# A change to a kernel

A Trainium2 kernel in Tile. Each change is traced through the code before it is run; then its result is given, and at the end why.

## The inputs

From the reference program:

~~~python
D_MODEL = 1024
BATCH = 1
SEQ = 1024
DEPTH = 2
GRID_W = 64
CTX_LEN = 256
N_MIXERS = 2
N_ATTN_LAYERS = (DEPTH + N_MIXERS - 1) // N_MIXERS
N_LRU_LAYERS = DEPTH // N_MIXERS
HEAD_DIM = 64
N_HEADS = D_MODEL // HEAD_DIM
N_KV_HEADS = 4
GQA_GROUP = N_HEADS // N_KV_HEADS
WINDOW = 128
BLOCK = 128
ROPE_BASE = 10000.0
D_RNN = 1280
LRU_BLOCK_W = 256
N_LRU_BLOCKS = D_RNN // LRU_BLOCK_W
CONV_W = 4
CONV_LEFT = 2
LRU_C = 8.0
D_FF = 4 * D_MODEL
N_MOD = 6
EPS = 1e-6
NEG_INF = -1e30
kernel_name = 'hybrid_swa_rglru_diffusion_block'
_drawn_inputs = setup_inputs
def setup_inputs(seed: int = 0) -> dict:
    key = jax.random.key(seed)
    ks = jax.random.split(key, 24)
    f32 = jnp.float32
    nrm = lambda k, shape, s: jax.random.normal(k, shape, f32) * s
    nqkv = (N_HEADS + 2 * N_KV_HEADS) * HEAD_DIM
    u = jax.random.uniform(ks[20], (N_LRU_LAYERS, 2, D_RNN), f32, 0.9, 0.999)
    s = u ** (1.0 / LRU_C)
    lam = jnp.log(s) - jnp.log1p(-s)
    return {
        'x': nrm(ks[0], (BATCH, SEQ, D_MODEL), 1.0),
        'c': nrm(ks[1], (BATCH, D_MODEL), 1.0),
        'ctx': nrm(ks[2], (BATCH, CTX_LEN, D_MODEL), 1.0),
        'c_ctx': nrm(ks[3], (D_MODEL,), 1.0),
        'ada_w': nrm(ks[4], (DEPTH, D_MODEL, N_MOD * D_MODEL), 0.5 * D_MODEL ** -0.5),
        'ada_b': nrm(ks[5], (DEPTH, N_MOD * D_MODEL), 0.01),
        'norm_g': 1.0 + nrm(ks[6], (DEPTH, 4, D_MODEL), 0.05),
        'mlp_w1': nrm(ks[7], (DEPTH, D_MODEL, D_FF), D_MODEL ** -0.5),
        'mlp_w2': nrm(ks[8], (DEPTH, D_FF, D_MODEL), D_FF ** -0.5),
        'attn_w_qkv': nrm(ks[9], (N_ATTN_LAYERS, D_MODEL, nqkv), D_MODEL ** -0.5),
        'attn_w_o': nrm(ks[10], (N_ATTN_LAYERS, N_HEADS * HEAD_DIM, D_MODEL), (N_HEADS * HEAD_DIM) ** -0.5),
        'attn_sink': nrm(ks[11], (N_ATTN_LAYERS, N_HEADS), 0.5),
        'lru_w_in': nrm(ks[12], (N_LRU_LAYERS, D_MODEL, 2 * D_RNN), D_MODEL ** -0.5),
        'lru_conv_w': nrm(ks[13], (N_LRU_LAYERS, CONV_W, D_RNN), CONV_W ** -0.5),
        'lru_conv_b': nrm(ks[14], (N_LRU_LAYERS, D_RNN), 0.01),
        'lru_w_a': nrm(ks[15], (N_LRU_LAYERS, 2, N_LRU_BLOCKS, LRU_BLOCK_W, LRU_BLOCK_W), LRU_BLOCK_W ** -0.5),
        'lru_b_a': nrm(ks[16], (N_LRU_LAYERS, 2, D_RNN), 0.01),
        'lru_w_i': nrm(ks[17], (N_LRU_LAYERS, 2, N_LRU_BLOCKS, LRU_BLOCK_W, LRU_BLOCK_W), LRU_BLOCK_W ** -0.5),
        'lru_b_i': nrm(ks[18], (N_LRU_LAYERS, 2, D_RNN), 0.01),
        'lru_lam': lam,
        'lru_w_out': nrm(ks[19], (N_LRU_LAYERS, D_RNN, D_MODEL), D_RNN ** -0.5),
    }
def setup_inputs(seed=0):
    import zlib
    import numpy as np
    out = dict(_drawn_inputs(seed))
    spreads = {}
    factors = {'attn_sink': 8.0, 'lru_conv_b': 8.0, 'lru_w_a': 3.07, 'lru_b_a': 200.0, 'lru_b_i': 64.0}
    for name, (base, spread) in spreads.items():
        noise = np.random.default_rng([zlib.crc32(name.encode()), seed]).standard_normal(out[name].shape)
        drawn = base * np.exp(spread * noise) if base else spread * noise
        out[name] = __import__('jax').numpy.asarray(drawn.astype(out[name].dtype))
    for name, factor in factors.items():
        out[name] = (out[name] * factor).astype(out[name].dtype)
    return out
~~~

## The kernel

This version passes the check below. Parts that the changes do not touch are left out, as marked.

~~~python
import math
from contextlib import ExitStack
import numpy as np
import concourse.bass as bass
from concourse import mybir
F32 = mybir.dt.float32
F32R = mybir.dt.float32r
BF16 = mybir.dt.bfloat16
AF = mybir.ActivationFunctionType
ALU = mybir.AluOpType
AX = mybir.AxisListType
PSUM = bass.MemoryType.PSUM
DRAM = bass.MemoryType.DRAM
P = 128
D = 1024
KT = 8
NX = 8
NC = 2
NT = NX + NC
NFF = 32
NR = 10
NB = 5
EPS = 1e-6
NEG = -1e30
GROUPS = ((0, 4), (4, 4), (8, 2))
SMALL = dict(ada_b=96, norm_g=64, conv=50, gate_b=40, lam=20, sink=16)
RAW0 = 6
XB = 10
KV0 = 4
WLO = ("DVE", "DVE")
# ... lines 31 to 36 stand in the diff
        self.start = start
        self.free = {s: [(0.0, "DMA", q) for q, m in (n if isinstance(n, list) else [(None, n)]) for _ in range(m)]
# ... lines 39 to 48 stand in the diff
        return self.add(order, [table[e] for e in order], key, fn, deps, take, free, tab)
    def when(self, deps, free, ns=0):
        return self.add("DMA", ns, -1e9, lambda *a: None, deps, free=free)
    def hold(self, cls, pool=None):
        i = next(i for i, f in enumerate(self.free[cls]) if f[2] is pool)
        h = ("held", len(self.got))
        self.got[h] = [(cls, self.free[cls].pop(i)[2])]
        return h
    def order(self):
        ops = self.ops
        users = [[] for _ in ops]
        wait = [len(o[3]) for o in ops]
        for i, o in enumerate(ops):
# ... lines 62 to 66 left out
        free = self.free
        tab = None
        bus = 0.0
# ... lines 70 to 73 left out
        at = []
        eps = self.keys["eps"]
# ... lines 76 to 87 left out
        while len(at) < len(ops):
            best = None
            for e, c in open_.items():
                ts = []
                for i in c:
# ... lines 93 to 99 left out
                    ts.append((t, i))
                if not ts:
                    continue
                lim = min(ts)[0] + eps.get(e, 0)
                k, t, i = min((ops[i][1] + (pen if ops[i][6] not in (None, tab) else 0), t, i) for t, i in ts if t <= lim)
                if best is None or t < best[0]:
                    best = t, i, e
            if best is None:
                raise RuntimeError("plan is stuck: " + str([(ops[i][0], ops[i][1], ops[i][4]) for c in open_.values() for i in c]))
            t, i, eng = best
            opts, key, fn, deps, take, fr, tb, _ = ops[i]
            for e, ns in opts:
# ... lines 112 to 119 stand in the diff
                f += 1283
            if eng != "DMA":
                end[eng] = f
            for x in fr:
                s, q = (x, None) if isinstance(x, str) else self.got[x[0]][x[1]]
                free[s].append((f, eng, q))
                free[s].sort(key=lambda x: x[0])
            at.append((t, i, eng, f))
            for u in users[i]:
                ready[u].append((f, eng))
                wait[u] -= 1
                if not wait[u]:
                    for e, ns in ops[u][0]:
# ... lines 133 to 137 left out
    def emit(self, tc):
        nc = tc.nc
        eng = {"ACT": nc.scalar, "DVE": nc.vector, "Pool": nc.gpsimd}
        self.at = sorted(self.order())
        with tc.manual_schedule(engines=set(self.ENG.values())):
            for t, i, e, f in self.at:
                arg = [eng[e]] if self.ops[i][7] else []
                self.ops[i][2](*arg, *[q for s, q in self.got[i] if q is not None])
# ... lines 146 to 152 left out
class Turns:
    def __init__(self, pools):
        self.pools = list(pools)
    def tile(self, *a, **kw):
        self.pools.append(self.pools.pop(0))
        return self.pools[-1].tile(*a, **kw)
# ... lines 159 to 168 stand in the diff
        self.filler = iter(())
        self.nid = 0
# ... lines 171 to 179 left out
    def raw(self, src, pool=None, tag="raw"):
        t = (pool or self.rawp).tile([P, 1024], F32, tag=tag, name=self.name("raw"))
        self.nc.sync.dma_start(out=t, in_=src)
        return t
    def wunit(self, src, pool=None, tag="w", hi="act", lo="dve"):
# ... lines 185 to 191 left out
        eng = nc.vector if lo == "dve" else nc.gpsimd
        eng.tensor_tensor(out=hl[:, 1], in0=t, in1=hl[:, 0].bitcast(F32), op=ALU.subtract)
        return hl
    def copy(self, e, out, x):
        (e.copy if e is self.nc.scalar else e.tensor_copy)(out=out, in_=x)
    def mm3(self, o, lh, ll, rh, rl, start, stop, on=False):
# ... lines 198 to 211 left out
    def hgen_k(self, k, g, xn, l, s, hp=None, lo="pool", full="dve"):
        nc = self.nc
        t0, n = GROUPS[g]
        T = n * P
        st = 1 if g == 2 else 0
        ph = self.trp.tile([P, 512], F32, tag="tr", name=self.name("ph"))
# ... lines 218 to 228 left out
        eng = nc.gpsimd if lo == "pool" else nc.vector
        eng.tensor_tensor(out=h[:, 1], in0=f[:, :T], in1=h[:, 0].bitcast(F32), op=ALU.subtract)
        return h
    def ada_tile(self, l, s, ft, streams, raw, junk):
        nc = self.nc
        for st in range(streams):
            last = st == streams - 1
# ... lines 236 to 250 left out
        for st in range(2):
# ... lines 252 to 269 left out
        for st in range(streams):
            pt = self.trp.tile([P, 512], F32, tag="tr", name=self.name("gt"))
# ... lines 272 to 284 left out
    def residuals(self, ts, proj, ys, G, xs, put, norm):
        nc = self.nc
        ts = list(ts)
        E = mybir.EngineType
# ... lines 289 to 308 left out
    def normed(self, x, dst, eng="pool"):
# ... lines 310 to 318 left out
    def run(self):
        tc, nc, A = self.tc, self.nc, self.A
        with ExitStack() as es:
# ... lines 322 to 324 left out
            self.sm = en(tc.tile_pool(name="sm", bufs=8))
            self.rawp = en(tc.tile_pool(name="rawp", bufs=3))
            self.wp = en(tc.tile_pool(name="wp", bufs=4))
            self.trp = en(tc.tile_pool(name="trp", bufs=2, space=PSUM))
# ... lines 329 to 363 left out
            self.attention_layer()
            if self.stop == "attn":
# ... lines 366 to 372 stand in the diff
        pool = lambda name, bufs: e.enter_context(self.tc.tile_pool(name=name, bufs=bufs, reuse_waits="tile"))
        self.yp = Places(pool("yp", 10), "y")
# ... lines 375 to 408 left out
    def project(self, e1, e, wox):
        tc, nc, A, Z = self.tc, self.nc, self.A, self.KEYS0
# ... lines 411 to 416 left out
        self.mm = en(tc.tile_pool(name="mm1", bufs=n["mm"], space=PSUM))
# ... lines 418 to 420 left out
        B = {}
        p = Plan(n, Z, start=dict(Q=2600.0, DVE=2600.0))
        LOAD = 1456
        self.srow = [srp.tile([P, D], F32, tag="sr", name=self.name("srow")) for st in range(2)]
# ... lines 425 to 442 left out
        for st in range(2):
# ... lines 444 to 476 left out
        mod, ada = {}, []
# ... lines 478 to 482 left out
        def row(raw, out, st, s, ft, l=0):
# ... lines 484 to 524 left out
                    e.tensor_tensor(out=W[c][j][:, 1], in0=z["raw"], in1=W[c][j][:, 0].bitcast(F32), op=ALU.subtract)
# ... lines 526 to 529 left out
        h, hop, trans = {}, {}, []
# ... lines 531 to 538 left out
        for g in range(3):
            t0, m = GROUPS[g]
            T = m * P
# ... lines 542 to 567 left out
        tab = {}
# ... lines 569 to 682 left out
    def attention(self, e, wox, h, W, tail):
        tc, nc, A = self.tc, self.nc, self.A
# ... lines 685 to 712 left out
        T = 0.0
        oT = {}
        G = {}
# ... lines 716 to 722 left out
    def plan_kv(self, p, h, W, t, key, pool, cls, rope, wdeps, hdeps, done=False, tabs=(), alts=False, defer=False):
# ... lines 724 to 743 left out
            z["tr"] = self.trp.tile([P, 512], F32, tag="tr", name=self.name("pk"))
            for g in range(4):
                nc.tensor.transpose(z["tr"][:, g * P:(g + 1) * P], z["kf"][:, 512 + g * P:512 + (g + 1) * P], self.ident)
        V = lambda i: self.V[:, t, :, i]
        last = None
# ... lines 749 to 752 left out
            k = p.any(PAIR(256), "Pool DVE" if alts else "Pool", key(12), lambda e: e.tensor_tensor(
                out=z["kf"][:, 0:256], in0=z["t"][0], in1=z["t"][1], op=ALU.add), [a], free=[cls])
# ... lines 755 to 757 left out
        v = p.add("DVE", 335, key(12), lambda: nc.vector.tensor_tensor(
            out=V(1), in0=z["v3"], in1=V(0).bitcast(F32), op=ALU.subtract), [v, a], free=["mm"])
        k = p.any(COPY(256), "ACT DVE" if alts else "ACT", key(13), lambda e: self.copy(e, z["khl"][:, :, 0], z["k3"]), [k])
        k = p.add("DVE", 335, key(13), lambda: nc.vector.tensor_tensor(
            out=z["khl"][:, :, 1], in0=z["k3"], in1=z["khl"][:, :, 0].bitcast(F32), op=ALU.subtract), [k])
# ... lines 763 to 788 left out
    def plan_unit(self, p, b, g, T, d, kv):
        nc, Z = self.nc, p.keys
        mm = nc.tensor.matmul
        z = {"P": {}, "pt": {}}
        lo, hi, keys = self.attn_keys(b)
# ... lines 794 to 796 left out
        V = [kv[t][1] for t in keys if t in kv]
# ... lines 798 to 800 left out
            sc = self.sm.tile([P, 16], F32, tag="sc", name=self.name("sc"))
            z["sc"] = [sc[:, 4 * i:4 * i + 4] for i in range(4)]
        def tq():
            z["tr"] = self.trp.tile([P, 512], F32, tag="tr", name=self.name("tq"))
            for j in range(4):
                nc.tensor.transpose(z["tr"][:, j * P:(j + 1) * P], z["q"][:, j * P:(j + 1) * P], self.ident)
# ... lines 807 to 811 left out
        def scores(j):
            S = self.sp.tile([P, 1024], F32, tag="S", name=self.name("S"))
# ... lines 814 to 824 left out
        def top(j):
            nmx, negm, l, es = z["sc"]
            nc.vector.tensor_reduce(out=nmx[:, j:j + 1], in_=z["S", j][:, 256:256 + n], op=ALU.max, axis=AX.X, negate=True)
            nc.vector.scalar_tensor_tensor(out=negm[:, j:j + 1], in0=nmx[:, j:j + 1], scalar=0.125,
                                           in1=self.nsink[:, g * 4 + j:g * 4 + j + 1], op0=ALU.mult, op1=ALU.min)
        def exp(j):
            nmx, negm, l, es = z["sc"]
# ... lines 832 to 834 left out
        def sink(pr):
            nmx, negm, l, es = z["sc"]
            nc.vector.tensor_tensor(out=es[:, pr], in0=negm[:, pr], in1=self.sink[:, g * 4 + pr.start:g * 4 + pr.stop], op=ALU.add)
        def esink(pr):
            es = z["sc"][3]
            nc.scalar.activation(out=es[:, pr], in_=es[:, pr], func=AF.Exp)
        def norm(pr):
            nmx, negm, l, es = z["sc"]
# ... lines 843 to 876 left out
        at = lambda name, x=0.0: T + d * (Z[name] + x)
# ... lines 878 to 900 left out
        last = None
        for i in range(len(keys)):
# ... lines 903 to 906 left out
            last = p.add("PE", 428, k + Z["pv"] * d, lambda i=i: pv(i), [o, last] + V, take=["pv"] if i == 0 else [], free=["pt"])
# ... lines 908 to 913 left out
    def plan_out(self, p, b, T, oT, Wo, G, late):
        nc, A, Z = self.nc, self.A, p.keys
# ... lines 916 to 942 left out
        st = b // NX
        if st not in G:
            def gate():
                G[st]["G"] = self.gp.tile([P, D], F32, tag="G", name=self.name("G"))
                self.gate_tile(0, 2, st, G[st]["G"])
# ... lines 948 to 950 left out
        for n in range(2):
            for s in range(12):
                k = T + Z["w"] + (12 * n + s) * Z["dw"]
                ks = {(2 * s) // 3, (2 * s + 1) // 3}
                dep = [oT[j // 2][0] for j in ks] + [oT[j // 2][1] for j in ks] + [Wop[j] for j in ks]
# ... lines 956 to 960 left out
        res = self.plan_residual(p, T, b, At("y"), yc, At("x"), x, G[st], put, True)
        G["last"] = res["g"]
        p.add("ACT" if late else "DMA", 60 if late else 2500, T, lambda: q.dma_start(out=self.xn_d[b], in_=z["y"]), [res["op"], res["put"]],
# ... lines 964 to 969 left out
    def places(self):
        return dict(t=[(self.yp, 10), (self.hp[0], 8), (self.hp[1], 8), (self.hidp, 4), (self.t4, 2)],
                    s=[(self.hp[2], 8), (self.hid2p, 2), (self.hf, 2), (self.rp, 2), (self.ep, 7)], w=4, raw=3, tr=2, mm=6)
    def layer0_mlp(self):
# ... lines 974 to 980 stand in the diff
                self.srow[st] = pool.tile([P, D], F32, tag="t4", name=self.name("srow"))
                dma(out=self.srow[st], in_=self.s_d[st].broadcast_to([P, D]))
            return f
        sr = [p.add("DMA", 2500, 30, srow(st), take=["t"]) for st in range(2)]
        xn, xop, xhold = {}, {}, {}
        for i, t in enumerate((8, 9, 0, 1, 2, 3, 4, 5, 6, 7)):
# ... lines 987 to 989 left out
            gone = p.when([], [], {4: 9000, 5: 9000, 6: 14000, 7: 27000}.get(t, 0))
            xop[t] = p.add("DMA", 2500, -5 + i * 0.1, load, [gone], take=["t"])
            xhold[t] = (xop[t], 0)
        tiles = lambda g: range(GROUPS[g][0], sum(GROUPS[g]))
        h, hop, hold, full = {}, {}, {}, {}
        put = {}
# ... lines 996 to 1016 left out
        B, H, ops = self.plan_forms(p, 20, h, hop, hold, full, 1)
        ctx = (h, [hold[k, 2] for k in range(KT)])
        rows = self.plan_ada(p, sr)
        pace = []
        for q in range(U // 2, NFF // 2):
            fin = q == NFF // 2 - 1
            pace.append(self.plan_seven(p, l, q, 100 + 20.0 * q, B, H if fin else [()] * 7, put, ops if q == U // 2 else [[]] * 7, [], ctx, (1, 0)))
            rows(1, 100 + 20.0 * q + 4, pace[-1])
        p.when([put["c", NFF // 2 - 1]], ctx[1])
        ys, yop, yh = {}, {}, {}
        m = 0
        last = pace[-2]
        for c, n in enumerate([2] + [4] * 6 + [2]):
# ... lines 1030 to 1042 stand in the diff
                z = {}
                def load(z=z, l=l, s=s, ft=ft):
                    z["raw"] = self.raw(self.A["ada_t"][l, s, ft])
                def row(i, z=z, l=l, s=s, st=st, ft=ft):
                    nc.vector.scalar_tensor_tensor(out=z["raw"] if i and st == 2 else self.junk, in0=z["raw"], scalar=1.0, in1=self.srow[i],
                                                   op0=ALU.mult, op1=ALU.mult, accum_out=self.mod[:, l, s, ft, i:i + 1])
                o = p.add("DMA", 2800, key, load, [dep], take=["raw"])
                for i in range(st):
                    o = p.add("DVE", 1230, key, lambda i=i, row=row: row(i), [o, sr[i]], free=["raw"] if i == st - 1 else [])
                done.append(o)
                if ft == KT - 1:
                    def total(l=l, s=s, st=st):
                        m = self.mod[:, l, s, :, 0:st]
                        ab = self.adab[:, l, s, :].unsqueeze(2).broadcast_to([P, KT, st])
# ... lines 1057 to 1063 stand in the diff
                left.clear()
        return rows
    def plan_ctx(self, p, key, j, z, o, zc, put):
        nc = self.nc
        a = j % 2
        def relu(pool=None):
            if pool is not None:
# ... lines 1071 to 1075 left out
        else:
            o = p.any(PAIR(512), "Pool DVE", key, lambda e: e.tensor_tensor(out=zc["r"], in0=zc["r"], in1=zc["r"], op=ALU.mult), [r])
            put["c", j // 2] = p.add("DMA", 2300, key, lambda: nc.sync.dma_start(out=self.hidc_d[j // 2], in_=zc["r"]), [o], free=[(zc["a"], 0)])
    def mlp(self, l, S):
        nc, A = self.nc, self.A
        B, U = S["B"], S["units"]
        slots = self.places()
        slots["t"] = [(q, 1) for q in S["free"] + sum(S["hold"], [])]
        p = Plan(slots, self.KEYS3)
        hold = [[(p.hold("t", q), 0) for q in v] for v in S["hold"]]
        put, pace = {}, []
        for q in range(U // 2 + 1, NFF // 2):
            pace.append(self.plan_seven(p, l, q, 20.0 * q, B, hold if q == NFF // 2 - 1 else [()] * 7, put))
        ys, yop, yh = {}, {}, {}
        m = 0
        last = pace[-2]
        for c, n in enumerate([2] + [4] * 7 + [2]):
            last = self.plan_second(p, l, 1000 + 100 * c, m, n, c, put, last, ys, yop, yh, (4, 5, 6, 7, 0, 1, 2, 3), None, c == 8)
            m += n
        p.emit(self.tc)
    def plan_second(self, p, l, K, m, n, c, put, last, ys, yop, yh, order, rows=None, fin=False):
        nc, A = self.nc, self.A
        hid, w2, hc = [], [], []
        ctx = len(order) > NX
        G, xs, xop = {}, {}, {}
        for j in range(m, m + n):
            deps = ([put[j, 0], put[j, 1]] if (j, 0) in put else []) + [last]
# ... lines 1103 to 1133 left out
    def plan_hidc(self, p, i, key, deps):
        nc = self.nc
        b = {}
        def load(pool):
            b["raw"] = pool.tile([P, 2, 256], F32, tag="r", name=self.name("rc"))
            nc.sync.dma_start(out=b["raw"], in_=self.hidc_d[i])
        r = p.add("DMA", 2500, key, load, deps, take=["s"])
        out = []
        for j in range(2):
            z = {}
            def f_hi(e, pool, z=z, j=j):
                z["hid"] = pool.tile([P, 2, 256], F32R, tag="h", name=self.name("hc"))
                self.copy(e, z["hid"][:, 0], b["raw"][:, j])
            def f_lo(e, z=z, j=j):
                e.tensor_tensor(out=z["hid"][:, 1], in0=b["raw"][:, j], in1=z["hid"][:, 0].bitcast(F32), op=ALU.subtract)
            a = p.any(COPY(256), "ACT DVE", key, f_hi, [r], take=["s"])
            z["op"] = p.any(PAIR(256), "DVE Pool", key, f_lo, [a])
            z["hold"] = (a, 0)
            out.append(z)
        p.when([z["op"] for z in out], [(r, 0)])
        return out
    def gate_in(self, pool, l, G):
        G["G"] = pool.tile([P, D], F32, tag="t4", name=self.name("G"))
        self.gate_tile(l, 5, 0, G["G"])
    def plan_seven(self, p, l, q, K, B, hold, put, ops=[[]] * 7, after=[], ctx=None, cols=(0, 1)):
        nc, A = self.nc, self.A
# ... lines 1160 to 1167 left out
        def split(name, src, deps, free, wide=True):
# ... lines 1169 to 1179 left out
        _, X = split("X", R(0, all_), [r[0]], [])
# ... lines 1181 to 1184 left out
        V = None if ctx is None else split("V", R(1, all_), [r[1]], [])[1]
# ... lines 1186 to 1189 left out
        if ctx is None:
            _, Y = split("Y", R(1, all_), [s1, s2], ["raw"])
            at = {5: ("Y", 0), 4: ("Y", 512)}
            fr = {5: [], 4: ["w"]}
        else:
            _, Y = split("S", R(1, lo_), [s1, s2], ["raw"], False)
# ... lines 1196 to 1219 left out
        u2 = p.add("DVE", 690, K + 1.5, lambda: v.tensor_tensor(out=z["u"], in0=z["u"], in1=z["be"], op=ALU.add), [u1, p6], free=["mm"])
        p5 = pe(2, 4, *at[5], "de", [Y], free=fr[5])
        p7 = pe(3, 6, "T", 0, "ga", [T3], free=[(t3, 0)])
        u3 = p.add("DVE", 690, K + 3.5, tile("c", lambda: v.tensor_tensor(out=z["c"], in0=z["u"], in1=z["ga"], op=ALU.add)), [u2, p7], take=["s"])
        c22 = p.add("DVE", 690, K + 3.6, lambda: v.tensor_tensor(out=z["c"], in0=z["c"], in1=z["de"], op=ALU.add), [u3, p5])
# ... lines 1225 to 1228 left out
        c21 = p.add("DVE", 690, K + 5.5, tile("f", lambda: v.tensor_tensor(out=z["f"], in0=z["u"], in1=z["ga"], op=ALU.add)), [p4, u3], take=["s"], free=["mm"])
        c12 = p.add("DVE", 690, K + 6.5, lambda: v.tensor_tensor(out=z["u"], in0=z["u"], in1=z["de"], op=ALU.add), [p3, c21], free=["mm"])
# ... lines 1231 to 1235 left out
                o = p.add("DVE", 605, key, lambda n=n: v.scalar_tensor_tensor(
                    out=z[n], in0=z[n], scalar=0.0, in1=z[n], op0=ALU.max, op1=ALU.mult), [o])
# ... lines 1238 to 1247 left out
    def plan_halves(self, p, src, key, deps):
        z = {"hold": [], "ops": []}
        def load():
            z["raw"] = self.raw(src)
        r = p.add("DMA", 2800, key, load, deps, take=["raw"])
        for n in range(2):
            s = slice(n * 512, n * 512 + 512)
            def f_hi(e, pool, n=n, s=s):
                z[n] = pool.tile([P, 2, 512], F32R, tag="h", name=self.name("hw"))
                self.copy(e, z[n][:, 0], z["raw"][:, s])
            def f_lo(e, n=n, s=s):
                e.tensor_tensor(out=z[n][:, 1], in0=z["raw"][:, s], in1=z[n][:, 0].bitcast(F32), op=ALU.subtract)
            a = p.any(COPY(512), "ACT DVE", key, f_hi, [r], take=["t"])
            z["ops"].append(p.any(PAIR(512), "DVE Pool", key, f_lo, [a]))
            z["hold"].append((a, 0))
        p.when(z["ops"], ["raw"])
        return z
    def plan_group(self, p, t, n, key, hid, w2, ys, yop, yh, first, free, hc=()):
# ... lines 1266 to 1274 left out
        def put_y(pool=None):
            if pool is not None:
                ys[t] = pool.tile([P, D], F32, tag="y", name=self.name("y"))
# ... lines 1278 to 1293 left out
    def plan_w(self, p, src, key, deps=(), hi="ACT DVE", lo="DVE Pool"):
        z = {}
        def load():
            z["raw"] = self.raw(src)
        def f_hi(e):
            z["w"] = self.wp.tile([P, 2, 1024], F32R, tag="w", name=self.name("w"))
            self.copy(e, z["w"][:, 0], z["raw"])
        def f_lo(e):
            e.tensor_tensor(out=z["w"][:, 1], in0=z["raw"], in1=z["w"][:, 0].bitcast(F32), op=ALU.subtract)
        o = p.add("DMA", 2800, key, load, deps, take=["raw"])
        o = p.any(COPY(D), hi, key, f_hi, [o], take=["w"])
        z["op"] = p.any(PAIR(D), lo, key, f_lo, [o], free=["raw"])
        return z
    def plan_cols(self, p, key, dk, w, h, hop, g, free=(), get=None, deps=()):
        T = GROUPS[g][1] * P
# ... lines 1309 to 1335 left out
    def plan_hgen(self, p, key, k, g, xn, deps, l, s, h, hop, hold, free=(), keep=None):
        nc = self.nc
        t0, n = GROUPS[g]
        T = n * P
        st = 1 if g == 2 else 0
        gs = self.mod[:, l, s + 1, k, st:st + 1]
        sh = self.mod[:, l, s, k, st:st + 1]
        z = {}
        ps = "mm" if k % 2 and self.KEYS2["hm"] else "tr"
        def trans():
            z["ph"] = (self.mm if ps == "mm" else self.trp).tile([P, 512], F32, tag=ps, name=self.name("ph"))
            for j in range(n):
                nc.tensor.transpose(z["ph"][:, j * P:(j + 1) * P], xn[t0 + j][:, k * P:(k + 1) * P], self.ident)
        def f_hi(pool):
            h[k, g] = pool.tile([P, 2, T], F32R, tag="h", name=self.name("h"))
            nc.scalar.activation(out=h[k, g][:, 0], in_=z["ph"][:, :T], func=AF.Identity, scale=gs, bias=sh)
        def full(e, pool):
            z["f"] = pool.tile([P, 512], F32, tag="hf", name=self.name("hf"))[:, :T]
            if e is nc.scalar:
                e.activation(out=z["f"], in_=z["ph"][:, :T], func=AF.Identity, scale=gs, bias=sh)
            else:
                e.tensor_scalar(out=z["f"], in0=z["ph"][:, :T], scalar1=gs, scalar2=sh, op0=ALU.mult, op1=ALU.add)
        def f_lo(e):
            e.tensor_tensor(out=h[k, g][:, 1], in0=z["f"], in1=h[k, g][:, 0].bitcast(F32), op=ALU.subtract)
        o = p.add("PE", n * 109, key, trans, deps, take=[ps], free=free)
        i = p.add("ACT", T * 0.833 + 240, key, f_hi, [o], take=["t" if n == 4 else "s"])
        f = p.any({"ACT": T * 0.833 + 240, "DVE": T * 1.04 + 190}, "DVE ACT", key, full, [o, i], take=["s"], free=[ps])
        hop[k, g] = p.any(PAIR(T), "DVE Pool", key, f_lo, [f], free=[(f, 0)] if keep is None else [])
        hold[k, g] = (i, 0)
        if keep is not None:
            keep[k, g] = z, f
    def plan_gate(self, p, key, l, s, st, deps=()):
        z = {}
        def load(pool):
            z["G"] = pool.tile([P, D], F32, tag="t4", name=self.name("G"))
            self.gate_tile(l, s, st, z["G"])
        z["op"] = p.add("DMA", 3000, key, load, deps, take=["t"])
        return z
# ... lines 1374 to 1399 left out
            o.append(p.add("DVE", 665, key, lambda n=n: nc.vector.scalar_tensor_tensor(
                out=x(n), in0=y(n), scalar=z["a"][:, 2:3], in1=x(n), op0=ALU.mult, op1=ALU.add), [r, g[n], xop]))
# ... lines 1402 to 1416 left out
    def plan_proj(self, p, t, key, src, W, ys, yop, first=False, last=(), yh=None):
        nc = self.nc
        for n in range(2):
# ... lines 1420 to 1427 left out
            def put_y(pool=None, n=n, z=z):
                if pool is not None:
                    ys[t] = pool.tile([P, D], F32, tag="y", name=self.name("y"))
# ... lines 1431 to 1435 left out
            o = p.add("PE", 3 * len(src) * 216, key + n * 0.1, step, [a["op"] for a in src] + [w["op"] for w in W], take=["mm"],
                      free=last if n else [])
            if first:
                yo = p.add("ACT", 480, key, put_y, [o, yop[t][0] if n else None], take=[] if n else ["t"], free=["mm"])
                if not n:
                    yh[t] = (yo, 0)
                    yop[t] = [yo, yo]
                yop[t][n] = yo
            else:
# ... lines 1445 to 1470 stand in the diff
        def load_x(t, l):
            def f(pool):
# ... lines 1473 to 1475 left out
        def put(l):
            def f(t):
                if t < NX:
                    dma(out=self.x_d[l, t], in_=xs[t])
# ... lines 1480 to 1486 stand in the diff
            res = []
            for i, t in enumerate(tiles(g)):
                xop[t] = p.add("DMA", 2500, kp[g] + i, load_x(t, 0), [hid[0, g]["op"]], take=["t"])
                fin = i == GROUPS[g][1] - 1
                self.plan_proj(p, t, kp[g] + i * Z["pi"], [hid[j, g] for j in range(F)], w2, ys, yop, False,
                               ([hid[j, g]["hold"] for j in range(F)] if fin else []) + (["w"] * F if fin and g == order[-1] else []))
                r = self.plan_residual(p, kp[g] + i * Z["pi"] + 0.5, t, ys, yop[t], xs, xop[t], G[1 if g == 2 else 0], put(1), True)
                p.when([r["put"], r["op"]], [(xop[t], 0)])
                xput[t] = r["put"]
                res.append(r)
            if g != 0:
# ... lines 1498 to 1510 stand in the diff
            if hf:
                W[n] = [self.plan_w(p, A["w_out"][2 * n + kt], k0 - 5, [wlast]) for kt in range(2)]
            elif n == NB - 2:
                W1 = [self.plan_w(p, A["w1"][1, j], k0, [wlast]) for j in range(2)]
            zs = [E["z"](n, kt, hf, k0) for kt in range(2)]
            for i in range(4):
                t = 4 * hf + i
                fin = i == 3
                pe = self.plan_proj(p, t, k0 + i * Z["wp"] / 8, zs, W[n], y2, yop2, n == 0,
                                    ([(z["hold"], 0) for z in zs] if fin else []) + (["w"] * 2 if fin and not hf else []), yh)
                if i == Z["bo"]:
                    wlast = pe
                if n == NB - 1:
                    xop[t] = p.add("DMA", 2500, k0, load_x(t, 1), [xput[t], wlast], take=["t"])
                    res = self.plan_residual(p, Z["r0"] + t, t, y2, yop2[t], xs, xop[t], G1, put(2), True)
                    p.when([res["put"], res["op"]], [(xop[t], 0)])
                    xn_op[t] = res
        h1, hop1, hold1, full = {}, {}, {}, {}
        U = 4
        W1 += [self.plan_w(p, A["w1"][1, j], Z["r0"], [wlast]) for j in range(2, U)]
        S = {"put": {}, "units": U}
        p.when(sum([xn_op[t]["g"] for t in range(NX)], []), [(G1["op"], 0)])
# ... lines 1533 to 1539 stand in the diff
                z, o = self.plan_cols(p, K + 5 + j, 0.3, W1[j], h1, hop1, g, ["w"] if g == 0 else [])
                use += z["pe"]
                r = p.add("ACT", 480, K + 5 + j, lambda pool, z=z: self.relu(z, pool), [o], take=["s"], free=["mm"])
                o = p.any(PAIR(512), "Pool DVE", K + 5 + j, lambda e, z=z: e.tensor_tensor(out=z["r"], in0=z["r"], in1=z["r"], op=ALU.mult), [r])
                S["put"][j, g] = p.add("DMA", 2300, K + 5 + j, lambda z=z, j=j, g=g: dma(
                    out=self.hid_d[1, j, :, g * 512:(g + 1) * 512], in_=z["r"]), [o], free=[(r, 0)])
            if g == 1:
                p.when(use, [hold1[k, 1] for k in range(KT // 2)])
        S["B"], S["hold"], ops = self.plan_forms(p, Z["r0"], h1, hop1, hold1, full)
        self.plan_seven(p, 1, U // 2, Z["r0"] + 60.0, S["B"], [()] * 7, {}, ops, [wlast])
        p.emit(self.tc)
        S["free"] = [q for t, eng, q in p.free["t"]]
        S["hold"] = [[p.got[i][n][1] for i, n in v] for v in S["hold"]]
# ... lines 1553 to 1556 left out
    def plan_forms(self, p, key, h, hop, hold, full, late=0):
        B = [[None] * 4 for _ in range(7)]
        H = [[None] * 4 for _ in range(7)]
        ops = [[None] * 4 for _ in range(7)]
        for i in range(4):
# ... lines 1562 to 1575 left out
            for n, v, o, last, k in ((6, "d", t3, t2, e), (5, "a", t2, t4, l), (4, "b", t1, t1, l), (3, "c", t4, t4, l)):
# ... lines 1577 to 1583 left out
                ops[n][i] = p.any(PAIR(512), "DVE Pool", k, f_lo, [a])
                p.when([ops[n][i], last], [(full[q[v]][1], 0)])
                H[n][i] = (a, 0)
                B[n][i] = (lambda z: lambda: z["t"])(z)
        return B, H, ops
    def plan_in(self, p, E, h, hop, hold):
        nc, A, Z = self.nc, self.A, self.KEYS2
        dma = nc.sync.dma_start
        E["u"], E["ge"] = {}, {}
        hist = []
# ... lines 1594 to 1600 stand in the diff
                    if g == 2:
                        z["c"] = pool.tile([P, 2, 256], F32, tag="c", name=self.name("prec"))
                    elif pool is not None:
# ... lines 1604 to 1607 left out
            es = {}
            for g in (2, 0, 1):
                fr = [hold[k, 2] for k in range(KT)] if g == 2 and m == NR - 1 else []
                z[g], o = self.plan_cols(p, key + (Z["al"] if g == 1 else 0.2 * g), 0.1, w, h, hop, g, fr + (["w"] if g == 1 else []))
                T = GROUPS[g][1] * P
                hist += z[g]["pe"]
                es[g] = p.any(COPY(T, True), "ACT DVE", key, ev(g), [o, es.get(0)], take=[["t"], [], ["s"]][g], free=["mm"])
# ... lines 1615 to 1620 left out
            def c0(pool, z=z, conv0=conv0):
                z["u"] = pool.tile([P, D], F32, tag="y", name=self.name("u"))
                conv0(z["x"], z["u"])
            def cc(z=z, conv0=conv0, tap=tap):
# ... lines 1625 to 1634 stand in the diff
                    dma(out=self.dbg["u"][m, :, 0:D], in_=z["u"])
            def store_c(m=m, z=z):
                dma(out=self.u_d[m, :, D:], in_=z["c"][:, 1])
                if "u" in self.dbg:
                    dma(out=self.dbg["u"][m, :, D:], in_=z["c"][:, 1])
            E["u", m] = [p.add("DMA", 2500, key, store, [o], free=[(u0, 0)]), p.add("DMA", 2200, key, store_c, [c], free=[(es[2], 0)])]
        for g in (0, 1):
            for m in range(NR):
                key = Z["g%d" % g] + Z["gp"] * m
                w = self.plan_w(p, A["w_in"][m], key - 3, [back(Z["bb"])])
                fr = [hold[k, g] for k in range(KT)] if m == NR - 1 else []
                z, o = self.plan_cols(p, key, 0.1, w, h, hop, g, fr + ["w"])
# ... lines 1647 to 1657 left out
    def plan_rec(self, p, E):
        nc, A, Z = self.nc, self.A, self.KEYS2
# ... lines 1660 to 1662 left out
        for n in range(NB):
# ... lines 1664 to 1666 left out
            def load(kt, n=n, u=u):
                def f(pool):
                    u[kt] = pool.tile([P, D], F32, tag="u", name=self.name("u"))
# ... lines 1670 to 1675 left out
            def split(kt, e, u=u, uh=uh):
                def f(pool):
                    uh[kt, e] = pool.tile([P, D], F32R, tag="uh", name=self.name("uh"))
                    if e == 0:
                        nc.vector.tensor_copy(uh[kt, 0], u[kt])
                    else:
                        nc.vector.tensor_tensor(out=uh[kt, 1], in0=u[kt], in1=uh[kt, 0].bitcast(F32), op=ALU.subtract)
                return f
            def split_c(kt, uc=uc, uhc=uhc):
                def f(pool):
                    uhc[kt] = pool.tile([P, 2, 256], F32R, tag="uh", name=self.name("uhc"))
                    nc.vector.tensor_copy(uhc[kt][:, 0], uc[0][:, kt])
                    nc.vector.tensor_tensor(out=uhc[kt][:, 1], in0=uc[0][:, kt], in1=uhc[kt][:, 0].bitcast(F32), op=ALU.subtract)
                return f
            deps = E["u", 2 * n] + E["u", 2 * n + 1] + [pace]
# ... lines 1691 to 1697 stand in the diff
                uhold += [(c, 0), (a, 0), (b, 0)]
# ... lines 1699 to 1705 stand in the diff
                    for i, q in enumerate(pools):
                        nm = ("r0", "i0", "a0", "r1", "i1", "a1", "rc0", "rc1", "ac")[i]
                        t[nm] = q.tile([P, D] if i < 6 else [P, 2, 256], F32, tag="c", name=self.name("g" + nm))
                def prod(jt, a, o, cc, w=w, t=t, uh=uh, uhc=uhc):
                    def f(*pools):
# ... lines 1711 to 1715 left out
                        for kt in range(2):
                            hl = [uhc[kt][:, e] if o == D else uh[kt, e][:, o:o + cc] for e in range(2)]
                            self.mm3(ps[:, :cc], W[:, 0, a, kt, js], W[:, 1, a, kt, js], hl[0], hl[1], kt == 0, kt == 1)
# ... lines 1719 to 1727 left out
                for jt in range(2):
                    for a in range(2):
                        for o, cc in ((D, 256), (0, 512), (512, 512)):
# ... lines 1731 to 1737 left out
                            sg[jt, a, o] = p.add("ACT", cc * 0.833 + 145, K + 0.1 * (jt * 6 + a * 3), sig(jt, a, o, cc), [x], free=["mm"],
                                                 tab="sig")
                pace = x
                nm = ("r0", "i0", "a0", "r1", "i1", "a1", "rc0", "rc1", "ac")
                own = {nm[i]: (first, i + 1) for i in range(9)}
# ... lines 1743 to 1746 left out
                ex, st, iu, bb = {}, {}, {}, {}
# ... lines 1748 to 1779 left out
                sc = {}
                for jt in range(2):
                    for c in (1, 0):
# ... lines 1783 to 1790 left out
                        x = p.add("ACT", sz * 0.833 + 93, q, f_sqrt, [st[jt, c]] + list(ex.values()), tab="sqrt")
                        bb[jt, c] = p.add("DVE", sz * 1.04 + 70, q, f_b, [x, iu[jt, c]], free=[] if c else [own["r%d" % jt]])
                    def f_scan(lo, hi, c, jt=jt, view=view, sl=sl, d=d, t=t):
                        def f():
                            a, y = view("a", jt)[c][:, lo:hi], view("i", jt)[c][:, lo:hi]
                            nc.vector.tensor_tensor_scan(out=sl(y), data0=sl(a), data1=sl(y), initial=0.0 if c else t["h", jt],
                                                         op0=ALU.mult, op1=ALU.add)
# ... lines 1798 to 1810 stand in the diff
                    yhold[d, jt] = own["i%d" % jt]
            for jt in range(2):
# ... lines 1813 to 1818 left out
                K = Z["c0"] + (2 * n + 1) * Z["cp"] + 4.5
                lg = p.add("DMA", 2500, K, load_g, [E["ge", m, 0], E["ge", m, 1], yt[1, jt][2][1]], take=["t"])
# ... lines 1821 to 1864 left out
def prep(i):
    f = lambda a: np.ascontiguousarray(a)
    fm = lambda a: np.moveaxis(np.asarray(a).reshape(a.shape[:-1] + (-1, P)), -1, 0).reshape(P, -1)
    A = {}
# ... lines 1869 to 1882 left out
    wg = np.stack([i["lru_w_a"][0], i["lru_w_i"][0]], axis=1).reshape(2, 2, NB, 2, P, 256)
# ... lines 1884 to 1903 left out
    A = {k: nc.dram_tensor(f"in_{k}", a.shape, F32, kind="ExternalInput").ap() for k, a in arrays.items()}
# ... lines 1905 to 1909 left out
~~~

## The check

Each version is built for the chip and then run in the instruction-level simulator with its race detector on. The run must end, and the outputs must be finite and agree with the reference within bounds. A version can fail by a data race, a semaphore race, a deadlock, NaN or inf, wrong values, a read of memory that it has not written, or a refusal by the build. The simulator fills memory that was never written with NaN and refuses most reads of bytes that still belong to an earlier tile. Tile gives a tile its slot at its first write; tiles of one tag take their slots in the order in which the code first writes them, while other ready work may be reordered; a deadlock over slots is found when the kernel is built.

## Change 1, to the kernel above

~~~diff
--- before.py
+++ after.py
@@ -31,6 +31,7 @@
 LATE = (6, 7)
 class Plan:
     ENG = {"PE": mybir.EngineType.PE, "ACT": mybir.EngineType.Activation, "DVE": mybir.EngineType.DVE, "Pool": mybir.EngineType.Pool}
+    CAL = {"PE": (1.045, 0), "ACT": (1, 105), "DVE": (1.077, 35), "Pool": (1.24, -56)}
     LAT = {"PE": 230, "ACT": 140, "DVE": 135, "Pool": 150, "DMA": 100, "Q": 900}
     def __init__(self, slots, keys, start={}):
         self.keys = keys
@@ -39,10 +40,13 @@
                      for s, n in slots.items()}
         self.ops = []
         self.got = {}
+        self.cal, self.base = keys.get("cal"), 0.0
     def add(self, eng, ns, key, fn, deps=(), take=(), free=(), tab=None):
         many = not isinstance(eng, str)
         opts = list(zip(eng, ns)) if many else [(eng, ns)]
-        self.ops.append((opts, key, fn, [d for d in dict.fromkeys(deps) if d is not None], take, free, tab, many))
+        if self.cal:
+            opts = [(e, n * self.CAL[e][0] + self.CAL[e][1] if e in self.CAL else n) for e, n in opts]
+        self.ops.append((opts, key + self.base, fn, [d for d in dict.fromkeys(deps) if d is not None], take, free, tab, many))
         return len(self.ops) - 1
     def any(self, table, order, key, fn, deps=(), take=(), free=(), tab=None):
         order = order.split()
@@ -112,8 +116,8 @@
                 open_[e].remove(i)
             self.got[i] = [(s, free[s].pop(0)[2]) for s in take]
             f = t + dict(opts)[eng]
-            if eng == "DMA" and dict(opts)[eng] >= 2000 and self.keys.get("bw"):
-                bus = max(t, bus) + self.keys["bw"] * (1 if dict(opts)[eng] > 2300 else 0.5)
+            if eng == "DMA" and dict(opts)[eng] >= 2000 and self.keys.get("bus"):
+                bus = max(t, bus) + self.keys["bus"] * (1 if dict(opts)[eng] > 2300 else 0.5)
                 f = max(f, bus + 1500)
             if tb is not None and tb != tab and eng == "ACT":
                 tab = tb
@@ -159,10 +163,10 @@
 class Body:
     KEYS = {'ctx': 0.706, 'kv': 0.956, 'q': -1.4, 'S': -0.826, 'dS': 0.182, 'v': 0.068, 'e': 0.292, 'n': -0.211, 'tp': 0.197, 'dt': 0.205, 'a': 0.087, 'pv': 0.593, 'o': 0.343, 'w': 0.695, 'dw': 0.162, 'r': 0.664, 'eps': {'ACT': 143.51971938059006, 'Pool': 265}}
     KEYS0 = {'cr': 32.6, 'x': [2.69, 4.49, -4.04, -3.82, 11.07, 11.46, 13.54, 8.52, 59.28, 46.73], 'a0': 6.01, 'ad': 4.7, 'ac': 7.11, 'cp': [1, 0, 0, 0, 1, 1, 0, 1, 1, 1, 1, 1, 0, 1, 0, 0], 'w': [2.18, 62.63, 75.38], 'wd': [13.74, 0.3, 15.36], 'h': [-24.73, 13.55, 40.24], 'hd': [3.18, 5.2, 4.18], 'tl': 19.32, 'blocks': [[[0, 1, 2, 3, 4, 5], [6, 7], [8, 9]], [[0, 1, 2], [3, 4], [5, 6], [7, 8, 9]], [[8, 9, 0], [1], [2], [3]]], 'cq': [1, 0, 0, 1, 0, 1, 0, 1, 1, 1, 1, 0, 0, 0, 0, 1, 1, 0, 1, 1, 0, 1, 1, 1], 'p': [32.68, -6.89, 47.14, 3.71, 20.15, -8.8, 64.94], 'pd': 7.27, 'p1': 82.17, 'qk': -8.12, 'k': 144.05, 'g': [45.38, 61.79, 109.14], 'gd': [5.61, 8.84, 15.66], 'alt': 1800, 'eps': {'Q': 0, 'PE': 0, 'Pool': 44, 'DVE': 27, 'ACT': 0}}
-    KEYS3 = dict(r=3, alt=200, bw=2300, eps=dict(DVE=100))
+    KEYS3 = dict(r=3, alt=200, bus=2300, eps=dict(DVE=100))
     KEYS2 = dict(m=(2.3, 0.68, 10.54), p=(7.5, 1.52, 9.72), h=(10.4, 11.24, 37.3), pi=0.66, a0=28.64, ap=9.33, al=-5.36, g0=155.5,
                  g1=151.7, gp=4.73, c0=98.5, cp=2.33, w0=312.9, wp=16.6, r0=389.52, spill=5, tab=122.87, alt=72.5, ba=8, bb=6, bw=9, bg=7,
-                 bo=0, hm=1, eps=dict(DVE=20, ACT=0, Pool=48))
+                 bo=0, hm=1, cal=1, bus=2300, eps=dict(DVE=20, ACT=0, Pool=48))
     def __init__(self, tc, A, out, dbg=None, stop=None):
         self.tc, self.nc, self.A, self.out = tc, tc.nc, A, out
         self.dbg, self.stop = dbg or {}, stop
@@ -366,7 +370,7 @@
                 return
             self.mlp_pools(es)
             self.mm = en(tc.tile_pool(name="mm2", bufs=6, space=PSUM, reuse_waits="tile"))
-            S = self.middle(self.layer0_mlp())
+            S = self.middle(*self.layer0_mlp())
             if self.stop != "lru":
                 self.mlp(1, S)
     def mlp_pools(self, e):
@@ -974,7 +978,8 @@
         nc, A = self.nc, self.A
         U, l = 4, 0
         dma = nc.sync.dma_start
-        p = Plan(self.places(), self.KEYS3, start=dict(PE=9000.0, DVE=5000.0, ACT=5000.0))
+        p = Plan(self.places(), self.KEYS2, start=dict(PE=9000.0, DVE=5000.0, ACT=5000.0))
+        p.cal = 0
         self.srow = [None, None]
         def srow(st):
             def f(pool):
@@ -1030,13 +1035,13 @@
             last = self.plan_second(p, l, 1000 + 100 * c, m, n, c, put, last, ys, yop, yh, (8, 9, 0, 1, 2, 3, 4, 5, 6, 7), rows)
             m += n
         rows(99, 1800, last)
-        p.emit(self.tc)
-        return ys, {t: p.got[yh[t][0]][0][1] for t in ys}
+        return p, ys, yop, yh, put, last
     def plan_ada(self, p, sr):
         nc = self.nc
         left = [(l, s, 2 if (l, s) in ((0, 5), (1, 0), (1, 1)) else 1, ft) for l, s in ((0, 5), (1, 0), (1, 1), (1, 2), (1, 3), (1, 4), (1, 5))
                 for ft in range(KT)]
         done = []
+        self.ada_op = {}
         def rows(n, key, dep):
             for _ in range(min(n, len(left))):
                 l, s, st, ft = left.pop(0)
@@ -1057,7 +1062,7 @@
                         nc.vector.tensor_tensor(out=m, in0=m, in1=ab, op=ALU.add)
                         self.mod_post(l, s, st)
                     gate = s in (2, 5)
-                    p.add("DVE", 800 if gate else 300, key, total, done[-KT:], take=["tr"] if gate else [], free=["tr"] if gate else [])
+                    self.ada_op[l, s] = p.add("DVE", 800 if gate else 300, key, total, done[-KT:], take=["tr"] if gate else [], free=["tr"] if gate else [])
             if not left:
                 p.when(done, [(x, 0) for x in sr])
                 left.append(None)
@@ -1445,26 +1450,25 @@
                 yo = yop.setdefault(t, [None, None])
                 yo[n] = p.add("DVE", 605, key, put_y, [o, yo[n]], free=["mm"])
         return o
-    def middle(self, yq):
+    def middle(self, p, ys, yop, yh, hput, last):
         nc, A, Z = self.nc, self.A, self.KEYS2
         E = {}
         F = 4
         order = (2, 0, 1)
-        p = Plan(self.places(), Z)
-        ys, yq = yq
-        yh = {t: (p.hold("t", yq[t]), 0) for t in range(NT)}
+        ada = self.ada_op
+        p.cal, p.base = 1, 2000.0
         tiles = lambda g: range(GROUPS[g][0], sum(GROUPS[g]))
         dma = nc.sync.dma_start
         m = NFF - F
-        w2 = [self.plan_w(p, A["w2"][0, m + j], 0) for j in range(F)]
-        G = {st: self.plan_gate(p, 2, 0, 5, st) for st in (1, 0)}
+        w2 = [self.plan_w(p, A["w2"][0, m + j], 0, [last]) for j in range(F)]
+        G = {st: self.plan_gate(p, 2, 0, 5, st, [ada[0, 5], last]) for st in (1, 0)}
         xs, xop, xh, xn_op, hid = {}, {}, {}, {}, {}
         km = dict(zip(order, Z["m"]))
         kp = dict(zip(order, Z["p"]))
         kh = dict(zip(order, Z["h"]))
-        hc = sum([self.plan_hidc(p, (m + j) // 2, 0, []) for j in range(0, F, 2)], [])
+        hc = sum([self.plan_hidc(p, (m + j) // 2, 0, [hput["c", (m + j) // 2], last]) for j in range(0, F, 2)], [])
         for j in range(F):
-            z = self.plan_halves(p, self.hid_d[0, m + j], 1, [])
+            z = self.plan_halves(p, self.hid_d[0, m + j], 1, [hput[m + j, 0], hput[m + j, 1], last])
             hid[j, 2] = hc[j]
             for g in range(2):
                 hid[j, g] = y = {"op": z["ops"][g], "hold": z["hold"][g], "z": z, "g": g}
@@ -1480,7 +1484,6 @@
                 if "x%d" % (l + 1) in self.dbg:
                     dma(out=self.dbg["x%d" % (l + 1)][t], in_=xs[t])
             return f
-        yop = {}
         xput = {}
         hn, hop, hold = {}, {}, {}
         for g in order:
@@ -1498,13 +1501,14 @@
                 p.when(sum([r["g"] for r in res] + ([] if g == 2 else [xn_op[0]]), []), [(G[1 if g == 2 else 0]["op"], 0)])
             xn_op[g] = sum([r["g"] for r in res], [])
             for k in range(KT):
-                self.plan_hgen(p, kh[g] + k * 0.1, k, g, ys, [r["op"] for r in res], 1, 0, hn, hop, hold,
+                self.plan_hgen(p, kh[g] + k * 0.1, k, g, ys, [r["op"] for r in res] + [ada[1, 0], ada[1, 1]], 1, 0, hn, hop, hold,
                                [yh[t] for t in tiles(g)] if k == KT - 1 else [])
+        E["dep"] = last
         self.plan_in(p, E, hn, hop, hold)
         self.plan_rec(p, E)
         y2, yop2 = {}, {}
         wlast = E["wpace"]
-        G1 = self.plan_gate(p, Z["w0"], 1, 2, 0, [wlast])
+        G1 = self.plan_gate(p, Z["w0"], 1, 2, 0, [wlast, ada[1, 2]])
         W = {}
         for q, (n, hf) in enumerate(((0, 1), (0, 0), (1, 1), (1, 0), (2, 1), (2, 0), (3, 1), (4, 1), (3, 0), (4, 0))):
             k0 = Z["w0"] + Z["wp"] * q / 2
@@ -1533,7 +1537,7 @@
         for g in (1, 0):
             K = Z["r0"] + 30 * (1 - g)
             for k in range(KT):
-                self.plan_hgen(p, K + k * 0.1, k, g, y2, [xn_op[t]["op"] for t in tiles(g)], 1, 3, h1, hop1, hold1,
+                self.plan_hgen(p, K + k * 0.1, k, g, y2, [xn_op[t]["op"] for t in tiles(g)] + [ada[1, 3], ada[1, 4]], 1, 3, h1, hop1, hold1,
                                [yh[t] for t in tiles(g)] if k == KT - 1 else [], full)
             use = []
             for j in range(U):
@@ -1594,7 +1598,7 @@
         back = lambda n: hist[-n] if len(hist) >= n else None
         for m in range(NR):
             key = Z["a0"] + Z["ap"] * m
-            w = self.plan_w(p, A["w_in"][NR + m], key - 3, [back(Z["ba"])])
+            w = self.plan_w(p, A["w_in"][NR + m], key - 3, [back(Z["ba"]), E["dep"]])
             z = {}
             def ev(g, m=m, z=z):
                 def f(e, pool=None):
@@ -1625,10 +1629,10 @@
                 conv0(z["c"][:, 0], z["c"][:, 1])
                 for i in (0, 1, 3):
                     tap(i, z["c"][:, 0], z["c"][:, 1])
-            o = u0 = p.add("DVE", 1200, key, c0, [es[1]], take=["t"])
+            o = u0 = p.add("DVE", 750, key, c0, [es[1]], take=["t"])
             for i in (0, 1, 3):
                 o = p.add("DVE", 1200, key, lambda i=i, z=z, tap=tap: tap(i, z["x"], z["u"]), [o], free=[(es[0], 0)] if i == 3 else [])
-            c = p.add("DVE", 1550, key, cc, [es[2]])
+            c = p.add("DVE", 1950, key, cc, [es[2]])
             def store(m=m, z=z):
                 dma(out=self.u_d[m, :, 0:D], in_=z["u"])
                 if "u" in self.dbg:
@@ -1691,7 +1695,7 @@
             luc = p.add("DMA", 2500, K - 4, load_c, deps, take=["s"])
             for kt in range(2):
                 lu.append(p.add("DMA", 2500, K - 4, load(kt), deps, take=["t"]))
-                c = p.add("DVE", 560, K - 4, split_c(kt), [luc], take=["s"])
+                c = p.add("DVE", 800, K - 4, split_c(kt), [luc], take=["s"])
                 a = p.add("DVE", 605, K - 4, split(kt, 0), [lu[kt]], take=["t"])
                 b = p.add("DVE", 1140, K - 4, split(kt, 1), [a], take=["t"])
                 uop += [c, a, b]
@@ -1699,7 +1703,7 @@
             yt, yhold = {}, {}
             for d in range(2):
                 K = Z["c0"] + (2 * n + d) * Z["cp"]
-                w = self.plan_w(p, A["wg"][n, d], K - 4, [gpe[-Z["bg"]] if gpe else None], "DVE ACT")
+                w = self.plan_w(p, A["wg"][n, d], K - 4, [gpe[-Z["bg"]] if gpe else E["dep"]], "DVE ACT")
                 gpe = []
                 t = {}
                 def alloc(pools, t=t):
@@ -1798,13 +1802,13 @@
                             t["h", jt] = y[:, hi - lo - 1:hi - lo] if d == 0 else y[:, 0:1]
                         return f
                     q = K + 3.5 + 0.3 * jt
-                    x = p.add("DVE", 340, q, f_scan(0, 256, 1), [bb[jt, 1]])
+                    x = p.add("DVE", 600, q, f_scan(0, 256, 1), [bb[jt, 1]])
                     if d == 0:
-                        x = p.add("DVE", 1200, q, f_scan(0, D, 0), [x, bb[jt, 0]], free=[own["a%d" % jt]])
+                        x = p.add("DVE", 2130, q, f_scan(0, D, 0), [x, bb[jt, 0]], free=[own["a%d" % jt]])
                         sc[jt] = [x, x]
                     else:
-                        x = p.add("DVE", 670, q, f_scan(512, D, 0), [x, bb[jt, 0]])
-                        sc[jt] = [p.add("DVE", 670, q, f_scan(0, 512, 0), [x], free=[own["a%d" % jt]]), x]
+                        x = p.add("DVE", 1140, q, f_scan(512, D, 0), [x, bb[jt, 0]])
+                        sc[jt] = [p.add("DVE", 1140, q, f_scan(0, 512, 0), [x], free=[own["a%d" % jt]]), x]
                 p.when([sc[0][0], sc[1][0]], [own["rc0"], own["rc1"], own["ac"]])
                 for jt in range(2):
                     yt[d, jt] = (t, "i%d" % jt, sc[jt])
~~~

### Trace

**1. Hunks in diff order.**
- `CAL`, `self.cal`, `self.base`: rescale planned durations and offset keys.
- `keys.get("bw")` becomes `keys.get("bus")`; KEYS3 renames it; KEYS2 gains `cal=1, bus=2300`.
- `run`: `self.middle(*self.layer0_mlp())`.
- `layer0_mlp`: plan built on KEYS2 with `p.cal = 0`; `p.emit` removed; returns six values.
- `plan_ada`: records `self.ada_op[l, s]`.
- `middle`: no new Plan and no `p.hold`; inherits classes t, s, w, raw, tr, mm; adds dependencies on `last`, `hput`, `ada`; `yop = {}` removed.
- `plan_hgen` and `plan_gate` calls: `ada` dependencies.
- `plan_in`, `plan_rec`: `E["dep"]`.
- Durations changed for conv, `split_c` and scans.

**2. Does calibration affect anything except planned time?** `opts = [(e, n * self.CAL[e][0] + self.CAL[e][1] if e in self.CAL else n) ...]` keeps each engine name, so `dict(opts)[eng]` still resolves. DMA is not in CAL, so `>= 2000` still tests the raw number. Pool's `1.24n - 56` is negative only below n = 46; the printed Pool options are `PAIR(256)` and larger, whose table is left out. Emission is `sorted(self.order())` by (t, i), so positive durations put a producer before its consumer. The cal keys only steer choices.

**3. Is the `bw` rename needed and complete?** KEYS2 has `bw=9`, another quantity. Under the old name the middle plan charged 9 ns per load. Now both plans read `"bus"`. A DMA of 2500 adds 2300 and one of 2200 adds 1150. No operand is involved.

**4. Does a KEYS3 key go missing?** KEYS3 holds `r, alt, bus, eps`; KEYS2 holds `alt`, `bus` and `eps` but no `r`. `order` reads `self.keys["eps"]`, present. `plan_seven`, `plan_forms` and `plan_hgen` already ran on a KEYS2 plan in `middle`, and `plan_hgen` names `self.KEYS2["hm"]` directly. `plan_second` and `plan_group` did not run on one. Their printed lines take no key table, and their bodies are partly left out, so the user of `r` is not visible. This stays a small open point.

**5. Priority.** Layer 0 keys reach 1700 for c = 7, plus 1800 for `rows(99, 1800, last)`. After `p.base = 2000.0` the first middle keys are about 2000. `when` uses -1e9, so the offset changes nothing there. Layer 0 work therefore precedes middle work on equal times.

**6. Who writes `hid_d[0, 28..31]` before `plan_halves` reads it?** F = 4, so m = 28. The loop `for q in range(U // 2, NFF // 2)` runs q = 2 to 15, covering j = 4 to 31. The read depends on `hput[m + j, 0], hput[m + j, 1]`, the same keys that `plan_second` tests with `(j, 0) in put`. For j = 0 these are `put[28, *]`, for j = 3 `put[31, *]`. The context halves use `hput["c", 14]` and `hput["c", 15]`. `plan_ctx` sets `put["c", j // 2]` on the odd j, 29 and 31, giving 14 and 15. Every read is planned after its store, and Tile then derives the waits from that order.

**7. Accumulators.** `ys` is the same dict; middle's `plan_proj(..., False, ...)` does `yo = yop.setdefault(t, [None, None])` and depends on `yo[n]`. Formerly None sufficed because layer 0 had been emitted. Now `yop` is the inherited one, so the add for w2 rows 28–31 follows the layer 0 add. The form that `plan_group` stores in `yop[t]` is left out. `plan_residual` receives `yop[t]`, and `plan_proj` fills two entries. Chunk sizes 2 + 6·4 + 2 = 28 still end where m = 28 begins.

**8. Y slots.** The old return read `p.got[yh[t][0]][0][1]`, so `yh[t]` is (op, 0) in this very plan. The `free` list `[yh[t] for t in tiles(g)]` at k == 7 resolves through `self.got[x[0]][x[1]]`. Later `plan_proj` with `first` overwrites `yh[t]` for y2, but the earlier lists were already built with the old tuples. No double release arises here.

**9. Modulation readers.**
- The ada list is (0,5), (1,0) to (1,5), seven times eight rows.
- `total` depends on `done[-KT:]`, the eight rows of one (l, s).
- The layer 0 gates wait for `ada[0, 5]`.
- hgen for l = 1, s = 0 reads mod 0 and mod 1, with both dependencies added. The later hgen reads 3 and 4, with `ada[1, 3], ada[1, 4]`.
- G1 reads s = 2 with `ada[1, 2]`.
- (1,5) is read only in `mlp`, a later plan.

After `rows(99, ...)` every entry exists before `middle` starts, so there is no KeyError and no unwritten `self.mod`.

**10. Late-bound closures.** Layer 0 functions now run after `middle` is built. They already ran after all layer 0 loops, and their loop values are bound by defaults where printed (`z=z, l=l, s=s, ft=ft`). `self.srow[i]` is looked up at emission, after `srow(st)` through dependency `sr[i]`. `middle` does not reassign `self.srow` in its printed lines.

**11. Can middle take slots early and starve layer 0?** Root loads are w2 (`[last]`), gates (`last`), hidc and halves (`last`), and w_in and wg (`E["dep"]`). Middle's `load_x(t, 0)` waits on `hid[0, g]["op"]`. The `u` loads wait on `E["u", ...]`. W and W1 wait on `wlast`. All follow `last`.

**12. Raw and w circularity.** After `last`, raw has 3 slots and w has 4. Four w2 units fill w and release raw after `f_lo`. Four halves use raw and class t. They carry keys 2000 and 2001, while the first w_in load has 2000 + 28.64 - 3. At equal feasible time the lower key goes first, so halves are not blocked by w_in loads waiting for w. The final projection frees four w slots. Any ada rows left for the last call (key 1800) would need only raw and DVE, with `sr` held for them. No cycle appears.

**13. Does layer 0 return its slots exactly?** A fresh `Plan(self.places())` used to erase any leak or excess. Context forms go back by `p.when([put["c", NFF // 2 - 1]], ctx[1])`, and B forms with H on `fin`. The `sr` pair goes back in `if not left: p.when(done, [(x, 0) for x in sr])`. That branch ends in `left.clear()`, so a second call with an empty list would release the pair again and inflate class t from 32. Fourteen calls in the pace loop use 14 of 56 rows, and `plan_second` gets `rows` eight times. Its row count per chunk is left out. If at most 41 of the remaining 42 rows go there, `rows(99, ...)` is the only emptying call. Repeated releases well before the end would already have oversold a pool in the old layer 0 plan. Only an excess at the very end would be new. This is the main remaining risk, a slot deadlock.

**14. Conv, split and scan hunks.** Only numbers such as 1200 to 750 and 670 to 1140 change. The functions, chains and `free=[own["a%d" % jt]]` are identical, and `t["h", jt]` is still set in chain order.

**15. Chip rules.** No instruction, operand, shape or tile is added, so PSUM stays at tr 2 plus mm 6, eight banks. The Trainium skill's PSUM page asks for separation by bank; the same tiles and automatic dependencies keep that. Merging places more work in one schedule, but each read is planned after its writer.

**16. Weighing.** No certain fault is found. The riskiest new access is the load of `hid_d[0, 28..31]` within the same schedule as its store, closed by `[hput[m + j, 0], hput[m + j, 1], last]`. The doubts left are slot bookkeeping in step 13 and the `r` key in step 4, both resting on lines left out. The forecast is a pass, with a slot deadlock as the likeliest alternative.

Verdict before the run: it passes the check (chance of passing: 77 in 100).

### Result

The version deadlocked.

~~~text
DeadlockException: Deadlock detected!
Tile raw_2351_14803 (needed by I-14804, InstDMACopy from kernel.py::186) is waiting for a slot of tag 'raw' of pool 'rawp' (bufs=3); all of that tag's slots are held by raw_2324_14521, raw_2333_14625, raw_2343_14738.
Tile gr0_2310_14446 (needed by I-14485, InstActivation from kernel.py::1727) is waiting for a slot of tag 'y' of pool 'yp' (bufs=10); all of that tag's slots are held by h_2218_13843, h_2221_13865, h_2224_13875, h_2225_13878, h_2231_13908, h_2238_13938, h_2262_14076, h_2269_14105, u_2296_14342, uh_2307_14427.
If the tiles on a line above must be live at the same time, raise bufs= for their tag or give some of them another tag.
  line 1910, in kernel: with _tile.TileContext(nc) as tc:
~~~

## Trying a fix

Step 13 named it: likely `plan_ada` releases `sr` more than once, and the carried-over plan now spends the surplus. So `gr0_2310_14446` gets an eleventh place in `yp` (bufs=10), beside eight `h`, `u_2296_14342` and `uh_2307_14427`; `raw_2351_14803` is probably stuck behind it. Release once.

~~~diff
--- before.py
+++ after.py
@@ -1064,8 +1064,7 @@
                     gate = s in (2, 5)
                     self.ada_op[l, s] = p.add("DVE", 800 if gate else 300, key, total, done[-KT:], take=["tr"] if gate else [], free=["tr"] if gate else [])
-            if not left:
+            if done and not left:
                 p.when(done, [(x, 0) for x in sr])
-                left.append(None)
-                left.clear()
+                done.clear()
         return rows
     def plan_ctx(self, p, key, j, z, o, zc, put):
~~~

The first call that empties `left` releases both places and clears `done`; later calls release nothing, and `add` has already copied its dependencies. Class t then enters the middle part with its real 32 places. The rows given out per chunk of `plan_second` stand in left-out lines, so another surplus may be the true source, and the changed schedule may expose an early release elsewhere, such as the `yh` release at k = 7. Chance of passing: 72 in 100.

The patched version passed the check.

The run confirms that one release per `srow` place removes the deadlock; it was not run on a chip. The patch leaves the plan as it was unless that branch is entered again, so the different outcome shows that `rows` found `left` empty more than once. How often it did, and at which calls, rests on left-out lines, and the order of holders behind the `raw` line stays unconfirmed. The patch cures the fault for the check, adds no dependency and keeps every part of change 1.

## Why change 1 failed

A place must be given back at most once per take. The rule comes from the code: `order` performs each release with `free[s].append((f, eng, q))` and never asks whether the place is already free. `left.append(None)` followed by `left.clear()` guards nothing. Before the change the fresh `Plan(self.places(), Z)` in `middle` discarded whatever surplus layer 0 had left.

On a chip. The build stops while the instructions are being ordered, so no program exists and nothing reaches a chip.

The trace in hindsight. Step 13 named the branch, then discounted it because "Repeated releases well before the end would already have oversold a pool in the old layer 0 plan". That timing was assumed. Every such `when` depends on `done`, which is complete once `left` is empty, so the first and the repeated releases all come due only after the last ada row, wherever their calls stand.

An excess does harm only with a later taker, and the diff deletes the fresh plan that step 13 itself credited with erasing one. So "Only an excess at the very end would be new" was too narrow: any excess that layer 0 had not spent is now carried into the middle part, whenever it arose. It should have weighed more in the forecast.

Step 12's "No cycle appears" weighed `raw` and `w` but assumed that class `t` was counted honestly. Step 8 cleared only `yh` of double release. Step 16 named a slot deadlock as the likeliest alternative, yet forecast a pass. The `r` key of step 4 was no fault: the patched version passed with the plan still on KEYS2.

To carry over. When two plans with their own slot accounts are merged into one, recheck that no hold is released more than once, and that a place needed later is released at all, above all in a branch such as `if not left:` that can run on several calls, because the discarded fresh account may have hidden a surplus.
